# A change to a kernel

A Trainium2 kernel in raw Bass. Each change is traced through the code before it is run; then its result is given, and at the end why.

## The inputs

From the reference program:

~~~python
D_MODEL = 1024
BATCH = 1
SEQ = 512
DEPTH = 1
CHUNK = 64
D_MIX = D_MODEL
D_A = D_MIX // 2
D_B = D_MIX - D_A
H_A = 8
DH_A = D_A // H_A
H_B = 8
DH_B = D_B // H_B
SGU_BLOCK = 128
Q_BLOCK = 128
D_FF = 2816
N_SUB = 3
OFF_Z_A = 0
OFF_Q = 2 * D_A
OFF_K = OFF_Q + D_B
OFF_V = OFF_K + D_B
OFF_F = OFF_V + D_B
N_IN = OFF_F + H_B
EPS = 1e-6
NEG_INF = -1e30
_first_inputs = first_inputs
_narrow_inputs = first_inputs
D_MIX_2 = D_MODEL
D_RWKV = D_MIX_2 // 2
D_CONV = D_MIX_2 - D_RWKV
HEAD_SIZE = 64
N_HEADS = D_RWKV // HEAD_SIZE
LORA_W = 64
LORA_A = 64
LORA_G = 128
CONV_WIDTH = 31
D_SHIFT = 3 * D_RWKV + LORA_W + LORA_A + LORA_G
D_IN = D_SHIFT + 2 * D_CONV
RMS_EPS = 1e-6
GN_EPS = 64e-5
LN_EPS = 1e-5
DECAY_SCALE = math.exp(-0.5)
_first_inputs_2 = second_inputs
_narrow_inputs_2 = second_inputs
DEPTH_3 = 2
ROPE_THETA = 10000.0
A_HEADS = D_MODEL // 128
A_HEAD_DIM = 64
D_A_3 = A_HEADS * A_HEAD_DIM
IDX_HEADS = 8
IDX_DIM = 32
TOPK_MAX = 256
B_HEADS = D_MODEL // 256
def setup_inputs(seed=0):
    out = dict(first_inputs(seed))
    for name, value in second_inputs(seed + 1).items():
        if name != "x":
            out[name + "_2"] = value
    for name, value in third_inputs(seed + 2).items():
        if name != "x":
            out[name + "_3"] = value
    return out
def setup_inputs(seed=0):
    import zlib
    import numpy as np
    out = dict(_drawn_inputs(seed))
    spreads = {}
    factors = {'ffn1_norm_post_2': 2.754,
     'g_mix_3': 8.0,
     'lam_q1_3': 8.0,
     'lam_k1_3': 8.0,
     'lam_q2_3': 8.0,
     'lam_k2_3': 8.0,
     'g_subln_3': 25.296,
     'g_ffn_3': 8.0,
     'g_final_3': 8.881}
    for name, (base, spread) in spreads.items():
        noise = np.random.default_rng([zlib.crc32(name.encode()), seed]).standard_normal(out[name].shape)
        drawn = base * np.exp(spread * noise) if base else spread * noise
        out[name] = jnp.asarray(drawn.astype(out[name].dtype))
    for name, factor in factors.items():
        out[name] = (out[name] * factor).astype(out[name].dtype)
    return out
~~~

## The kernel

This version passes the check below. Parts that the changes do not touch are left out, as marked.

~~~python
from contextlib import ExitStack
import numpy as np
import concourse.bass as bass
from concourse import mybir
F32 = mybir.dt.float32
F32R = mybir.dt.float32r
BF16 = mybir.dt.bfloat16
ACT = mybir.ActivationFunctionType
ALU = mybir.AluOpType
AX = mybir.AxisListType.X
P = 128
S = 512
D = 1024
# ... lines 14 to 16 left out
NT = S // P
# ... lines 18 to 34 left out
    def add(self, name, k=1):
        self.n[name] = self.n.get(name, 0) + k
        return self.n[name]
class Chain:
    def __init__(self, eng, sem):
        self.eng, self.sem, self.n = eng, sem, 0
    def __call__(self, ins):
        self.n += 1
        ins.then_inc(self.sem, 1)
        self.eng.wait_ge(self.sem, self.n)
# ... lines 45 to 48 left out
    def until(self, n):
        self.eng.wait_ge(self.sem, n)
# ... lines 51 to 55 left out
def mix_sub(kind, name, pre, shift, post, layer=0):
    units = {
        "mix1": [("f1", 1), ("u1", 2), ("v1", 2), ("q1", 2), ("k1", 2), ("va1", 2)],
        "mix2": [("pc2", 4), ("lora2", 1), ("k2", 2), ("r2", 2), ("v2", 2)],
        "mix3": [(f"ik3_{layer}", 1), (f"iq3_{layer}", 1), (f"qa3_{layer}", 2), (f"ka3_{layer}", 2), (f"va3_{layer}", 2),
                 (f"qb3_{layer}", 2), (f"kb3_{layer}", 2), (f"vb3_{layer}", 2)],
    }[kind]
    return dict(kind=kind, name=name, pre=pre, shift=shift, post=post, layer=layer,
# ... lines 64 to 77 left out
def build_program(nc, T, plan):
    n_w = len(stream(plan))
    ctx = ExitStack()
    def sb(name, shape, dt=F32):
        return ctx.enter_context(nc.sbuf_tensor(name, shape, dt))
    with ctx:
        X = sb("X", [P, KD, S])
# ... lines 85 to 87 left out
        with nc.sbuf_tensor("A_HEAD", [P, 12, S], F32), nc.sbuf_tensor("AWH", [P, UNIT], F32R) as AWH, \
             nc.sbuf_tensor("AWL", [P, UNIT], F32R) as AWL:
            pass
        A = sb("A", [P, KF, S])
        R = sb("R", [P, S])
        R0 = sb("R0", [P, S])
        V = sb("V", [P, S])
        with nc.sbuf_tensor("DECAY", [P, S], F32R) as DECAY:
            pass
        SG = sb("SG", [P, 2, S])
        ONES = sb("ONES", [P, P])
        PV = sb("PV", [P, T["pv"].shape[1]])
        CV = sb("CV", [P, VECTORS * KD])
        CN = sb("CN", [P, T["cn"].shape[1]])
        sb("LINE", [P, 40])
        with nc.sbuf_tensor("EH", [P, KD, S], F32R) as EH, nc.sbuf_tensor("EL", [P, KD, S], F32R) as EL:
            pass
        E = sb("E", [P, 16, S])
        with nc.sbuf_tensor("HH", [P, KD, S], F32R) as HH, nc.sbuf_tensor("HL", [P, KD, S], F32R) as HL, \
             nc.sbuf_tensor("AH", [P, 2, 2, S], F32R) as AH, nc.sbuf_tensor("AL", [P, 2, 2, S], F32R) as AL:
            pass
        G = sb("G", [P, 24, S])
        ST = sb("ST", [P, 64])
        Y, SQ = A[:, 0:KD, :], A[:, KD:2 * KD, :]
        PS = [ctx.enter_context(nc.psum_tensor(f"PS{b}", [P, S], F32)) for b in range(8)]
# ... lines 113 to 117 left out
        cols, cn = T["cols"], T["cncols"]
        sems = {}
        def sem(name):
            if name not in sems:
                sems[name] = ctx.enter_context(nc.semaphore(name))
            return sems[name]
# ... lines 124 to 132 left out
        for s_, sub_ in enumerate(plan["subs"]):
# ... lines 134 to 137 left out
            w_ += sum(c for _, c in sub_["units"])
# ... lines 139 to 171 left out
        def ada_arrives(eng, a, i=0):
            if a < ADA_FIRST:
                eng.wait_ge(first_loaded[a], 16)
            else:
                n = a - ADA_FIRST
                eng.wait_ge(ada_loaded[n % ADA_SLOTS], 16 * (n // ADA_SLOTS + 1) + 16 // ADA_SLOTS * i)
        def out_wait(eng, t, n):
            if n < 2 * NT - 1:
                eng.wait_ge(out_done, t("out") + n + 1)
            else:
                eng.wait_ge(w_used, t("w"))
# ... lines 183 to 186 left out
        for s_, sub_ in enumerate(SUBS_):
# ... lines 188 to 191 left out
        def gains_arrive(eng, s):
            if s in MADE:
                eng.wait_ge(gains_ready, 2 * (MADE.index(s) + 1))
            else:
                eng.wait_ge(gains_loaded, 32 * (LOADED.index(s) + 1))
# ... lines 197 to 215 left out
        proj_evac, consts_ready = sem("proj_evac"), sem("consts_ready")
        IDENT = const("ident")
        def two_halves(x):
            flat = x.rearrange("p a s -> p (a s)")
            return [flat[:, 0:5 * S // 2], flat[:, 5 * S // 2:5 * S]]
# ... lines 221 to 237 left out
        def turn_plan(pairs, beside):
# ... lines 239 to 243 left out
            turns = [x for x in slots if x[0] == "turn"]
            last = {n: max(x for x, y in enumerate(turns) if y[1] == n) for n in range(len(pairs))}
            return slots, turns, last
        def turn_bank(t, slots, key):
            return PM[TURN_BANKS[(t("slots") + slots.index(key)) % 2]]
        def pe_attention(pe, t, pairs, before_scores=lambda n: None, before_turns=lambda: None, beside={}, add=None,
                         before_attend=lambda n: None, after_first=lambda: None):
            g0, e0 = t("pairs"), t("turns_done")
            slots, turns, last_turn = turn_plan(pairs, beside)
# ... lines 253 to 256 left out
            def additions(pair, x, i):
                added = pair["added"](x, i)
                for a, (left, right, c0) in enumerate(added):
                    last = nc.tensor.matmul(score_bank(x, i)[:, c0:c0 + right.shape[-1]], left, right, start=False,
# ... lines 261 to 285 left out
            def free_bank(key):
                s = slots.index(key)
# ... lines 288 to 292 left out
            def turn(n, k):
# ... lines 294 to 306 left out
                released.append((pt_evac, e0 + turns.index(("turn", n, k)) + 1))
            def attend(n):
# ... lines 309 to 316 left out
                for a, b in enumerate((0, 1, 3, 2)):
                    if b in needs:
                        pe.wait_ge(pt_evac, e0 + turns.index(("turn", n, needs[b])) + 1)
                    for x in heads:
                        rows = slice(64 * x, 64 * x + 64) if pair["two"] else slice(0, P)
                        last = nc.tensor.matmul(PM[BANK_O][rows, b * P:S], pair["v"](x, b),
                                                PT[:, x, K_AT[b]:K_AT[b] + S - b * P], start=a == 0, stop=a == NT - 1)
# ... lines 324 to 340 left out
            t.add("turns_done", len(turns))
        def act_attention(act, t, pairs, beside={}, between=lambda n: None, after_scores=lambda n: None):
            g0, e0 = t("pairs"), t("turns_done")
            slots, turns, last_turn = turn_plan(pairs, beside)
# ... lines 345 to 360 left out
            def copy_turned(n, k):
                if ("turn", n, k) not in slots:
                    return
                e = e0 + turns.index(("turn", n, k))
# ... lines 365 to 369 left out
                if len(to.shape) == 3:
# ... lines 371 to 384 left out
            t.add("turns_done", len(turns))
        def dve_attention(dve, t, pairs, chain, beside={}, between=lambda n: None, meanwhile=lambda n: None, weighed=lambda n: None):
            g0 = t("pairs")
            slots, turns, _ = turn_plan(pairs, beside)
# ... lines 389 to 441 left out
            t.add("turns_done", len(turns))
            dve.wait_ge(pv_evac, t("pairs"))
        def pe_bank(pe, t, j):
            if j >= 8:
                pe.wait_ge(proj_evac, t("proj") + j - 7)
            return j % 8
        TOKEN_BLOCKS = 3
        def pe_token_unit(pe, t, h, w, u, banks, free=lambda i: None, order=range(NT)):
            h["unit_arrives"](w + u)
            wh, wl = (x.rearrange("p (k c) -> p k c", k=4) for x in PLACE[w + u])
            for n, i in enumerate(order):
# ... lines 453 to 463 left out
        def act_token_blocks(act, t, used, evacuate, order=range(NT)):
            tokens = t.add("tokens", TOKEN_BLOCKS) - TOKEN_BLOCKS
            for n, i in enumerate(order):
# ... lines 467 to 493 left out
        def pool_mix1(pool):
# ... lines 495 to 498 left out
            pool.dma_start(WT1, T["sgu_w"]).then_inc(m1_loads, 16)
            for x, name in ((LNG, "ln_g"), (LNB, "ln_b"), (SGB, "sgu_b")):
                pool.dma_start(x, T[name]).then_inc(m1_loads, 16)
        def pe_mix1(pe, t, sub, h):
# ... lines 503 to 505 left out
            proj0 = t("proj")
            def gating_unit():
                pe.wait_ge(v_normed, 1)
                pe.wait_ge(wt_masked, 1)
                pe.wait_ge(proj_evac, proj0 + 17)
# ... lines 511 to 537 left out
            pe.wait_ge(proj_evac, t.add("proj", j))
# ... lines 539 to 553 left out
        def act_mix1(act, t, sub, h):
# ... lines 555 to 560 left out
            nc.scalar.activation(F2, F1, ACT.Abs).then_inc(proj_evac, 1)
            for n in (1, 2):
                done(n)
                for c in range(2):
                    m = 2 * (n - 1) + c
                    nc.scalar.activation(U1[:, m, :], PM[(1 + m) % 8][:], ACT.Gelu_apprx_tanh).then_inc(proj_evac, 1)
# ... lines 567 to 571 left out
            act_token_blocks(act, t, w + 5, lambda i: nc.scalar.activation(
                V1[:, i, :], PM[(5 + i) % 8][:], ACT.Gelu_apprx_tanh).then_inc(proj_evac, 1))
            split(w + 6)
            for n in (5, 6):
                done(n)
                for c in range(2):
                    m = 2 * (n - 5) + c
                    nc.scalar.activation(Q1[:, m, :], PM[(9 + m) % 8][:], ACT.Copy, scale=0.125).then_inc(proj_evac, 1)
# ... lines 580 to 583 left out
                    chain(nc.scalar.activation(ST1[:, :, 8], ST1[:, :, 7], ACT.Ln))
                    nc.scalar.activation(ST1[:, :, 8], ST1[:, :, 8], ACT.Exp, scale=-0.5).then_inc(ln_r0, 1)
                    chain(nc.scalar.activation(F2, F2, ACT.Exp, scale=-1.0))
                    nc.scalar.activation(F2, F2, ACT.Ln, bias=1.0).then_inc(lf_done, 1)
            for n in (7, 8):
                done(n)
                for c in range(2):
                    m = 2 * (n - 7) + c
                    nc.scalar.activation(K1[:, m, :], PM[(13 + m) % 8][:], ACT.Copy).then_inc(proj_evac, 1)
                split(w + n + 2)
            done(9)
            split(w + 11)
            for m in range(4):
                act.wait_ge(ya_ready, m + 1)
# ... lines 598 to 603 stand in the diff
                act.wait_ge(pv_evac, m + 1)
                nc.scalar.activation(SQ[:, m, :], YB1[:, m, :], ACT.Square).then_inc(sq_done, 1)
            def between(n):
                if n == -1:
                    h["rsqrt"](4, bank=PM[BANK_O])
                if n in (2, 3):
                    square(n - 2)
            act_attention(act, t, pairs_fox(), between=between)
            h["high"](Y, order=K_ORDER["mix1"], part=(0, 1, 2, 3))
            square(2)
            square(3)
            h["rsqrt"](4, bank=PM[1])
            h["high"](Y, order=K_ORDER["mix1"], part=(4, 5, 6, 7))
        def dve_mix1(dve, t, sub, h):
# ... lines 618 to 622 left out
            base = t("proj")
            for i in range(NT):
                dve.wait_ge(proj_evac, base + 6 + i)
# ... lines 626 to 652 left out
            chain(nc.vector.tensor_scalar(NCR, CN[:, 0:S], 0.0, None, ALU.mult))
# ... lines 654 to 666 left out
            t.add("proj", 21)
# ... lines 668 to 689 left out
        kinds_ = [sub_["kind"] for sub_ in plan["subs"]]
        QA3, KA3, VA3 = E[:, 0:4, :], E[:, 4:8, :], E[:, 8:12, :]
        QB3, KB3, VB3 = A[:, 0:4, :], A[:, 4:8, :], A[:, 12:16, :]
        PB3 = [[x[:, 0:3, :].rearrange("p a s -> p (a s)") for x in (E[:, 12:16, :], A[:, 16:19, :])], two_halves(G[:, 0:5, :])]
        IQ3, IK3, OB3 = A[:, 16:18, :], A[:, 18, :], G[:, 12:16, :]
        SC3 = A[:, 19:22, :].rearrange("p a s -> p (a s)")
        SC_AT = {1: 0, 2: 256, 3: 640}
        ROPE = {64: (G[:, 16, :], G[:, 17, :]), 32: (G[:, 18, :], G[:, 19, :])}
        TURN3 = [G[:, 20, :], G[:, 21, :], R0[:]]
        SIN3 = [V[:], R[:]]
        MK3 = G[:, 22:24, :].rearrange("p a s -> p (a s)").bitcast(BF16)
        W3 = sb("W3", [P, NT, 8])
        M8 = sb("M8", [P, 8])
        GLU_LAST = sb("GLU_LAST", [P, S + 30])
# ... lines 704 to 710 stand in the diff
        sub_squared, sub_summed, sub_read, sub_r0 = (sem(n) for n in ("sub_squared", "sub_summed", "sub_read", "sub_r0"))
        dots_done, dots_read, weighed, keys_taken = (sem(n) for n in ("dots_done", "dots_read", "weighed", "keys_taken"))
        lam_in, lam_sum, lam_exp = sem("lam_in"), sem("lam_sum"), sem("lam_exp")
        TOPK = 128
        MARK = -3.0e38
        LAM_INIT = [0.8 - 0.6 * float(np.exp(-0.3 * layer)) for layer in range(2)]
        N_PROJ3 = 28
        ROPED = [(0, 0, 32, IK3)] + [(1, c, 32, IQ3[:, c, :]) for c in range(2)]
        for first_unit, x_ in ((2, QA3), (8, QB3), (4, KA3), (10, KB3)):
            for m_ in range(4):
                ROPED.append((first_unit + m_ // 2, m_ % 2, 64, x_[:, m_, :]))
        ROPED.sort(key=lambda r: (r[0], r[1]))
        ROUNDS = [(i, n) for i in (1, 2, 3) for n in range(TOPK // 8)]
        DOTS = [(i, hd) for i in (1, 2, 3) for hd in range(8)]
        SLOTS3 = [(3, 1), (4, 0), (4, 1), (5, 0), (5, 1), (6, 0), (7, 0), (8, 0)]
        DOTS_AFTER = {x: DOTS[3 * n:3 * n + 3] for n, x in enumerate(SLOTS3)}
        TAKES = {4: 3, 5: 4, 6: 7, 7: 9, 8: 8, 9: 4, 10: 2, 11: 2, 12: 3, 13: 1}
# ... lines 728 to 733 stand in the diff
        for u_ in range(1, U3):
            for c_ in (0, 1):
                AUX3 += [("dots", d) for d in DOTS_AFTER.get((u_, c_), [])]
        BANK3 = {key: 6 + n % 2 for n, key in enumerate(AUX3)}
        PROJ3, n_ = {}, 0
        for u_ in range(U3):
            k_ = {0: 2, 6: 0, 7: 4, 12: 0, 13: 4}.get(u_, 2)
            PROJ3[u_] = list(range(n_, n_ + k_))
            n_ += k_
        assert n_ == N_PROJ3
        def pair_diff(hd):
            return dict(two=False, q=lambda i: QB3[:, hd, i * P:(i + 1) * P], k=lambda w: KB3[:, hd, 0:w],
                        added=lambda x, i: [(IDB[:], MKB[:], i * P)], scale=0.125, v=lambda x, k: VB3[:, k, hd * P:(hd + 1) * P],
                        dest=OB3[:, hd, :], minus=LAM[:, 7:8], p=PB3, floor=FLOOR[:, :, hd])
        def pair_dsa(m):
            return dict(two=True, q=lambda i: QA3[:, m, i * P:(i + 1) * P], k=lambda w: KA3[:, m, 0:w],
                        added=lambda x, i: [(IDB[:], MK3[:, SC_AT[i]:SC_AT[i] + (i + 1) * P] if i else MKB[:], 0)],
                        scale=0.125, v=lambda x, k: VA3[:, k, (2 * m + x) * 64:(2 * m + x + 1) * 64],
                        dest=Y[:, m, :], minus=None, p=PB3)
        PAIRS3 = [pair_diff(hd) for hd in range(4)] + [pair_dsa(m) for m in range(4)]
        SUB_AT = {6: (0,)}
        def bank3(j):
            return j % 6 if j < 24 else 4 + (j - 24 + 2) % 4
        pool_t = Tally()
        def pool_mix3(pool, name):
            w0, hl0 = starts[name]
            pool.wait_ge(hl_done, hl0)
# ... lines 761 to 771 stand in the diff
                pool.tensor_tensor(to, x, SIN3[n % 2], ALU.add).then_inc(roped, 1)
                pool.wait_ge(roped, n_all)
        def pe_mix3(pe, t, sub, h):
            w, proj0, turns0, dots0 = t("w"), t("proj"), t("turns"), t("dots")
            def bank(j):
                if bank3(j) >= 6:
                    pe.wait_ge(dots_read, dots0 + len(DOTS))
                elif j >= 6:
                    pe.wait_ge(proj_evac, proj0 + (j - 5 if j < 24 else bank3(j) + 19))
                return PM[bank3(j)]
            def aux(key):
                n = AUX3.index(key)
                if n >= 2:
                    kind, before = AUX3[n - 2]
                    if kind == "dots":
                        pe.wait_ge(dots_read, dots0 + DOTS.index(before) + 1)
# ... lines 788 to 792 left out
            def dot(d):
                i, hd = d
                if d == DOTS[0]:
                    pe.wait_ge(roped, turns0 + 3)
                r0 = 32 * (hd % 4)
                nc.tensor.matmul(aux(("dots", d))[:, 0:(i + 1) * P], IQ3[r0:r0 + 32, hd // 4, i * P:(i + 1) * P],
                                 IK3[r0:r0 + 32, 0:(i + 1) * P], start=True, stop=True).then_inc(dots_done, 1)
            def between(u):
                def after(c):
                    if u == 1 and c == 0:
                        t.add("iw")
                        pe.wait_ge(proj_evac, proj0 + 2)
# ... lines 805 to 813 left out
            for u in range(1, U3):
# ... lines 815 to 817 left out
                elif u not in TOKENS3:
                    h["unit_arrives"](w + u)
                    h["project"](w + u, [bank(j) for j in PROJ3[u]], between=between(u))
                elif u < 12 and TOKENS3[u][1] == 0:
                    for x in range(2):
                        pe_token_unit(pe, t, h, w + u, x, [bank3(j) for j in PROJ3[u + 1]], lambda i: bank(PROJ3[u + 1][i]))
                        between(u + x)(0)
            t.add("turns", len(ROPED))
            t.add("dots", len(DOTS))
            t.add("proj", N_PROJ3)
            t.add("keys_taken")
            last_banks = [bank3(j) for j in PROJ3[13]]
            pe_token_unit(pe, t, h, w + 12, 0, last_banks, lambda i: bank(PROJ3[13][i]))
            def before_scores(n):
                if n < 4:
                    pe.wait_ge(roped, t("turns") - 3 + n)
                if n == 0:
                    pe.wait_ge(proj_evac, proj0 + 22)
                if n == 4:
                    pe.wait_ge(keys_taken, t("keys_taken"))
            def last_values():
                pe_token_unit(pe, t, h, w + 12, 1, last_banks, order=(3, 0, 1, 2))
                pe.wait_ge(proj_evac, t("proj") - 3)
# ... lines 841 to 854 left out
                    pe.wait_ge(sub_root, t.add("sub_root"))
                    for j in range(4):
                        rows = slice(32 * j, 32 * j + 32)
                        last = nc.tensor.matmul(PM[j][:], IDENT[rows, 32 * j:32 * j + 1].to_broadcast([32, P]), R[rows, :],
                                                start=True, stop=True)
                    last.then_inc(sub_spread, 1)
            pe_attention(pe, t, PAIRS3, before_scores, before_turns=lambda: pe.wait_ge(proj_evac, t("proj")), beside=SUB_AT, add=sums_of_squares, before_attend=spread_roots,
                         after_first=last_values)
            t.add("w", U3)
            t.add("sub_y", 4)
            def freed(i):
                if i == 1:
                    pe.wait_ge(pv_evac, t("pairs"))
                if i in (2, 3):
# ... lines 869 to 875 stand in the diff
                    act.wait_ge(dots_done, n)
                    if n > 2:
                        act.wait_ge(weighed, n - 2)
                    nc.scalar.activation(SG[:, n % 2, 0:(i + 1) * P], PM[BANK3["dots", (i, hd)]][:, 0:(i + 1) * P],
                                         ACT.Relu, scale=float(32 ** -0.5)).then_inc(dots_read, 1)
            def token_blocks(u):
                act_token_blocks(act, t, w + u + 1, lambda i: nc.scalar.activation(
                    TOKENS3[u][0][:, i, :], PM[bank3(PROJ3[u][i])][:], ACT.Copy).then_inc(proj_evac, 1))
            for u in range(U3 - 1):
                if u in TOKENS3 and TOKENS3[u][1]:
                    token_blocks(u)
                    read_dots(u, 0)
                    split(w + u + 2)
                    continue
                read_dots(u, 0)
                act.wait_ge(w_used, w + u + 1)
                read_dots(u, 1)
                split(w + u + 2)
                for c, j in enumerate(PROJ3[u]):
                    ps = PM[bank3(j)]
                    if u == 0 and c == 1:
                        ins = nc.scalar.activation(IW3, ps[0:8, :], ACT.Copy, scale=float(8 ** -0.5))
                    else:
                        n = [(r[0], r[1]) for r in ROPED].index((u, c))
                        if turns0 + n >= 3:
# ... lines 901 to 906 stand in the diff
                if u == 1:
                    act.wait_ge(iw_turned, t.add("iw"))
                    nc.scalar.activation(W3[:].rearrange("p i h -> p (i h)"), PM[BANK3["weights", 0]][:, 0:8 * NT], ACT.Copy)\
                        .then_inc(iw_taken, 1)
# ... lines 911 to 916 stand in the diff
                nc.scalar.activation(SQ[:, j, :], OB3[:, j, :], ACT.Square).then_inc(sub_squared, 1)
            def sub_squares(n):
                for j in {4: (0, 1), 5: (2, 3)}.get(n, ()):
                    sub_square(j)
            def last_block(i):
                nc.scalar.activation(VB3[:, i, :], PM[bank3(PROJ3[13][i])][:], ACT.Copy).then_inc(proj_evac, 1)
            def beside_scores(n):
                if n == -1:
                    act.wait_ge(token_done, t("tokens") + 1)
                    last_block(3)
                if n == 7:
                    act.wait_ge(sub_read, t.add("sub_read"))
                    h["chain"](nc.scalar.activation(R0[:], V[:], ACT.Ln))
                    nc.scalar.activation(R0[:], R0[:], ACT.Exp, scale=-0.5).then_inc(sub_r0, 1)
# ... lines 931 to 949 left out
                if m == 5:
                    act.wait_ge(pv_done, g0 + 8)
            h["high"](Y, given=KD, order=K_ORDER["mix3"], ready=ready)
        def dve_mix3(dve, t, sub, h):
            w, split, chain = t("w"), h["split"], h["chain"]
            turns0, dots0, proj0, layer = t("turns"), t("dots"), t("proj"), sub["layer"]
            dve.wait_ge(m3_loads, 64 * t.add("m3"))
            lam = cols[f"lam{layer}"]
            nc.vector.tensor_tensor(LAM[:, 0:2], PV[:, lam:lam + 2], PV[:, lam + 2:lam + 4], ALU.mult).then_inc(lam_in, 1)
            g_sub = col(f"g_sub{layer}", 0)
            chain(nc.vector.tensor_scalar(g_sub, g_sub, 1.0 - LAM_INIT[layer], None, ALU.mult))
            rounds = list(ROUNDS)
            def rope(n, r):
# ... lines 963 to 970 stand in the diff
            def weigh(i, hd):
                n = dots0 + DOTS.index((i, hd)) + 1
                dve.wait_ge(dots_read, n)
                relu, weight = SG[:, n % 2, 0:(i + 1) * P], W3[:, i, hd:hd + 1]
                if hd == 0:
                    ins = nc.vector.tensor_scalar(scores(i), relu, weight, None, ALU.mult)
                else:
                    ins = nc.vector.scalar_tensor_tensor(scores(i), relu, weight, scores(i), ALU.mult, ALU.add)
                ins.then_inc(weighed, 1)
                dve.wait_ge(weighed, n)
                if hd == 7:
                    chain(nc.vector.memset(SC3[0:64, SC_AT[i] + i * P + 64:SC_AT[i] + (i + 1) * P], -BIG))
            def take(i, n):
# ... lines 984 to 990 left out
            for u in range(U3 - 1):
                for n, r in turns_of(u - 1):
# ... lines 993 to 997 left out
                if u == 1:
                    dve.wait_ge(lam_exp, t.add("lam"))
                    chain(nc.vector.tensor_tensor(LAM[:, 7:8], LAM[:, 3:4], LAM[:, 2:3], ALU.subtract))
                    chain(nc.vector.tensor_scalar(LAM[:, 7:8], LAM[:, 7:8], -LAM_INIT[layer], None, ALU.add))
# ... lines 1002 to 1004 left out
            t.add("proj", N_PROJ3)
            t.add("turns", len(ROPED))
            t.add("dots", len(DOTS))
# ... lines 1008 to 1040 left out
        NC2 = S // CH
# ... lines 1042 to 1047 left out
        GLU = A[:, 8:12, :].rearrange("p a s -> p (a s)")[:, 0:3 * (S + TAPS - 1)].rearrange("p (m s) -> p m s", m=3)
# ... lines 1049 to 1078 left out
        CHUNKS2 = 14
# ... lines 1080 to 1089 left out
        for m_ in range(4):
            pe_steps += [("t", m_, 0, par) for par in PARS]
            dve_steps += [("ml", m_, 1)] + [("t", m_, 0, par) for par in PARS]
            for l_ in range(1, 6):
# ... lines 1094 to 1119 left out
                dve_steps += [("inv", m_, l_, par) for par in PARS if l_ < 5] + [("t", m_, l_, par) for par in PARS]
# ... lines 1121 to 1139 left out
        step_at = {e: {k: n + 1 for n, k in enumerate(x)} for e, x in (("pe", pe_steps), ("act", act_steps), ("dve", dve_steps))}
        def stepper(eng, name):
            order = {"pe": pe_steps, "act": act_steps, "dve": dve_steps}[name]
            at = [0]
            def raise_(ins, *key, landed=True):
# ... lines 1145 to 1147 left out
                if landed and name != "pe":
                    eng.wait_ge(step_sem[name], at[0])
            def after(who, *key):
                eng.wait_ge(step_sem[who], step_at[who][key])
            return raise_, after
        def glu(m, n):
            return GLU[:, m, n:n + S] if m < 3 else GLU_LAST[:, n:n + S]
# ... lines 1155 to 1160 left out
        def tap(eng, m, n):
            src, weight = glu(m, n), col("conv_dw", 4 * n + m)
            if n == 0:
                return eng.tensor_scalar(C2[:, m, :], src, weight, col("conv_b", m), ALU.mult, ALU.add)
            return eng.scalar_tensor_tensor(C2[:, m, :], src, weight, C2[:, m, :], ALU.mult, ALU.add)
        def pool_mix2(pool):
            w0, hl0 = starts["m2"]
            pool.wait_ge(w_used, w0)
            pool.dma_start(LU2, T["lora_up"]).then_inc(m2_loads, 16)
            pool.dma_start(GU2, T["g_up"]).then_inc(m2_loads, 16)
            pool.dma_start(LEVELS[:, 0:7 * CH + 160], T["levels"]).then_inc(m2_loads, 16)
# ... lines 1172 to 1177 left out
        def pe_mix2(pe, t, sub, h):
            w, proj0 = t("w"), t("proj")
# ... lines 1180 to 1213 left out
            t.add("proj", CHUNKS2)
# ... lines 1215 to 1234 left out
        def pe_pairs(pe, raise_, after):
            mm = nc.tensor.matmul
            def products(m, a):
# ... lines 1238 to 1246 left out
                for b in range(2):
                    for n in range(NT):
                        for c, to in enumerate(CHUNK_ROWS):
                            tk = slice(n * P + c * CH, n * P + (c + 1) * CH)
                            for par, ro in enumerate(CHUNK_ROWS):
# ... lines 1252 to 1263 left out
            def x_products(m, l, par):
                after("dve", "ml", m, l)
                after("dve", *(("inv", m, l - 1, par) if l > 1 else ("t", m, 0, par)))
# ... lines 1267 to 1293 left out
            def read_queries(m):
# ... lines 1295 to 1299 left out
                for n in range(NT):
                    for par, to in enumerate(CHUNK_ROWS):
                        for c, rows in enumerate(CHUNK_ROWS):
                            last = mm(tile(fill(c)[to, :], n), tz(par, n, 0, rows), au(m, par, 2, n, rows), start=True, stop=True)
                raise_(last, "r", m)
            def local_values(m):
                for n in range(NT):
                    for part in range(2):
                        for par, to in enumerate(CHUNK_ROWS):
                            for c, rows in enumerate(CHUNK_ROWS):
# ... lines 1310 to 1312 left out
            def merges(m):
                after("act", "yl", m)
                for n in range(NT):
                    for x in range(3):
                        for par, to in enumerate(CHUNK_ROWS):
                            for c, rows in enumerate(CHUNK_ROWS):
# ... lines 1319 to 1322 left out
            def token_rows(m):
                after("dve", "hat", m)
                pe.wait_ge(shifted, CHUNKS2)
# ... lines 1326 to 1434 left out
        def act_mix2(act, t, sub, h):
# ... lines 1436 to 1439 left out
            def evacuate(u):
                for c in range(2):
                    q = 2 * (u - 4) + c
                    ac(chunk_of(q), PM[unit_banks(u)[c]][:], ACT.Copy, scale=OM2[:, mu_of(q):mu_of(q) + 1]).then_inc(proj_evac, 1)
            for u in range(U2):
# ... lines 1445 to 1479 left out
                    raise_(ac(R0[:], R0[:], ACT.Exp, scale=-0.5), "kk r0", landed=False)
                    after("pe", "kk")
                    for m in range(4):
                        last = ac(TMP2[m], B2[:, m, :], ACT.Identity, scale=col("k_a", m), bias=OM2[:, 14 + m:15 + m])
                    raise_(last, "t2", landed=False)
                    for m in range(4):
                        last = ac(RKB2[:, m * P:(m + 1) * P], const("blocks"), ACT.Copy, scale=col("r_k", m))
                    raise_(last, "rkb", landed=False)
                    raise_(ac(INV2, DEC2, ACT.Exp, scale=DECAY), "inverse")
                    raise_(ac(DEC2, DEC2, ACT.Exp, scale=-DECAY), "decays", landed=False)
                elif u == 9:
                    for m in range(4):
                        after("pe", "bonus", m)
# ... lines 1493 to 1498 stand in the diff
                return x.rearrange("p (n c t) -> p n c t", c=2, t=CH)[:, :, c, :]
            def local_values(m):
                after("dve", "r", m)
                for c in range(2):
                    last = ac(chunks(V2[:, m, :], c), fill(c)[:, 4 * CH:8 * CH].rearrange("p (n t) -> p n t", t=CH), ACT.Copy)
                raise_(last, "yl", m, landed=False)
            def merges(m):
                after("pe", "mg", m)
                for c, dest in enumerate((B2, KK2)):
                    last = ac(dest[:, m, :], fill(c)[:], ACT.Copy)
                raise_(last, "mg", m, landed=False)
            for m in range(4):
                for l in range(1, 6):
# ... lines 1512 to 1553 left out
        def dve_mix2(dve, t, sub, h):
# ... lines 1555 to 1574 left out
            def shift(u):
                for c in range(2):
                    q = 2 * (u - 4) + c
                    dest = chunk_of(q)
                    dve.wait_ge(proj_evac, t("proj") + q + 1)
                    v.scalar_tensor_tensor(dest[:, 1:], PM[unit_banks(u)[c]][:, 0:S - 1], col("mu", mu_of(q)), dest[:, 1:],
# ... lines 1581 to 1645 left out
            t.add("proj", CHUNKS2)
# ... lines 1647 to 1703 left out
            t.add("proj", -CHUNKS2)
            shift(U2 - 1)
            t.add("proj", CHUNKS2)
            masked(0, 1, 0)
            masked(0, 1, 1)
            for m in range(4):
# ... lines 1710 to 1714 left out
                for l in range(1, 6):
# ... lines 1716 to 1728 left out
                    if l == 4:
                        dve.wait_ge(shifted, CHUNKS2)
# ... lines 1731 to 1734 left out
                    for par in range(2):
                        after("pe", "t", m, l, par)
                        if l < 5:
                            grow(0, par, "inv", m, l, par)
# ... lines 1739 to 1760 left out
            raise_(v.tensor_tensor(C2, C2, MU2.unsqueeze(1).to_broadcast([P, 4, S]), ALU.subtract), "c centred", landed=False)
# ... lines 1762 to 1789 left out
        def pool_gains(pool, s):
# ... lines 1791 to 1794 left out
            for c, to in enumerate(GAINS[s]):
                pool.dma_start(to, T["row_" + name][:, S * c:S * c + S]).then_inc(gains_loaded, 16)
        def pool_mixers(pool):
            for s, sub in enumerate(plan["subs"]):
# ... lines 1799 to 1810 left out
        for s_, sub_ in enumerate(plan["subs"]):
            n_sub_hl += 2 * KD if s_ else KD
            starts[sub_["name"]] = (n_sub_w, n_sub_hl)
            n_sub_w += sum(c for _, c in sub_["units"])
# ... lines 1815 to 1818 left out
        def _(sp):
            sp.dma_start(PV[:], T["pv"]).then_inc(params, 16)
            sp.dma_start(ONES[:], T["ones"]).then_inc(params, 16)
            if plan["ada"]:
                for a in range(ADA_FIRST):
                    sp.dma_start(ada_raw(a), T["ada"][a]).then_inc(first_loaded[a], 16)
                    if a == 1:
                        sp.dma_start(X[:], T["x"].rearrange("(m p) s -> p m s", p=P)).then_inc(x_loaded, 16)
            else:
                sp.dma_start(X[:], T["x"].rearrange("(m p) s -> p m s", p=P)).then_inc(x_loaded, 16)
            def load(w, i=0):
                if w >= 2:
                    sp.wait_ge(w_lo, w - 1 + i)
                src = T["w"][bass.ds(w + i, 1), :, :].rearrange("o p n -> (o p) n")
                sp.dma_start(RAW[:, w % 2, :], src).then_inc(raw_loaded[w % 2], 16)
            load(0)
            sp.dma_start(CN[:], T["cn"]).then_inc(cn_loaded, 16)
# ... lines 1836 to 1841 left out
            for i in range(NT):
                sp.wait_ge(out_ready, 2 * i + 2)
                sp.dma_start(T["out"][i * P:(i + 1) * P, :], HG[:, i, :]).then_inc(stored, 16)
            sp.wait_ge(stored, 16 * NT)
        @block.gpsimd
        def _(pool):
            if plan["ada"]:
                def load_ada(a, i=0):
                    pool.wait_ge(ada_used, a - ADA_SLOTS + 1 + i)
                    src = T["ada"][bass.ds(a + i, 1), :, :].rearrange("o p n -> (o p) n")
# ... lines 1852 to 1857 left out
            pool.dma_start(XT, T["xn"].rearrange("(t p) d -> p t d", p=P)).then_inc(xn_loaded, 16)
            pool_mixers(pool)
        @block.tensor
        def _(pe):
# ... lines 1862 to 1871 left out
            def project(w, banks, first=False, between=lambda c: None):
                wh, wl = blocks(w)
                xh, xl = halves(t("layer"))
# ... lines 1875 to 1933 left out
            def part(src, w, i, tokens, begins, ends):
                wh, wl = (x.rearrange("p (k c) -> p k c", k=2) for x in PLACE[w])
                for c in range(2):
                    for n, (xh, xl) in enumerate(src):
                        last = mm3(PS[2 * i + c][:], xh[:, tokens], xl[:, tokens], wh[:, n, c * S:(c + 1) * S],
                                   wl[:, n, c * S:(c + 1) * S], begins and n == 0, ends and n == 1)
# ... lines 1940 to 1960 left out
            def enter(s):
# ... lines 1962 to 1964 left out
                for half in range(2):
                    cols_ = slice(256 * half, 256 * half + 256)
                    for n, banks in enumerate(units):
# ... lines 1968 to 2093 left out
            for s, sub in enumerate(plan["subs"]):
                if s == 0:
                    pe.wait_ge(cv_read, 1)
                else:
                    t.add("layer")
# ... lines 2099 to 2107 left out
        def _(act):
# ... lines 2109 to 2125 left out
            def norm_in(order, following=lambda: None):
                if t("norms"):
                    act.wait_ge(stat_done, t("norms"))
                for j, m in enumerate(order):
# ... lines 2130 to 2134 left out
            def gains(s):
                for c, to in enumerate(GAINS[s]):
                    act.wait_ge(gains_made, 2 * MADE.index(s) + c + 1)
                    src = (PS[1 + c] if plan["subs"][s]["kind"] == "mix1" else PS[c])
                    nc.scalar.activation(to, src[:], ACT.Copy).then_inc(gains_ready, 1)
            def boundary(s, sub):
                post, onward = sub["post"], s + 1 < len(plan["subs"])
                last_w = t("w")
                def square_out(i):
                    if i:
                        act.wait_ge(sqh_done, t("sqh") + 2 * i)
                    for c in range(2):
                        out_wait(act, t, 2 * i + c)
                        nc.scalar.activation(JUNK[0][:, c * S:(c + 1) * S], PS[2 * i + c][:], ACT.Square,
# ... lines 2149 to 2277 left out
            for s, sub in enumerate(plan["subs"]):
# ... lines 2279 to 2293 left out
        def _(dve):
# ... lines 2295 to 2311 left out
            def low(src, shift=None, order=range(KD)):
                def one(m):
                    dve.wait_ge(hh_done, hh0 + list(order).index(m) + 1)
# ... lines 2315 to 2383 left out
            def boundary(s, sub):
# ... lines 2385 to 2387 left out
                def gained(i):
                    if i == 0:
                        gains_arrive(dve, s)
                    for c in range(2):
                        dve.wait_ge(sqh_done, t("sqh") + 2 * i + c + 1)
                        nc.vector.scalar_tensor_tensor(HG[:, i, c * S:(c + 1) * S], PS[2 * i + c][:], factor, GAINS[s][c],
# ... lines 2394 to 2398 left out
                def add_out(i):
                    if not post:
                        for c in range(2):
                            out_wait(dve, t, 2 * i + c)
                            to = XT[:, i, c * S:(c + 1) * S]
# ... lines 2404 to 2414 left out
                def normed(i):
# ... lines 2416 to 2424 left out
                    for c in range(2):
                        nc.vector.scalar_tensor_tensor(HG[:, i, c * S:(c + 1) * S], XT[:, i, c * S:(c + 1) * S], stat(i, 6), GAINS[s][c],
# ... lines 2427 to 2484 left out
            def ada_sums(a, i=0):
# ... lines 2486 to 2493 left out
                for n, half in enumerate((4, 2, 1)):
# ... lines 2495 to 2530 left out
            for s, sub in enumerate(plan["subs"]):
# ... lines 2532 to 2545 left out
def more_vectors(a, v):
    v["fox_b"] = np.concatenate([a["fox_b_f"][0], np.zeros(P - 8, np.float32)])
    v["gnorm_a"] = a["gnorm_a_g"][0]
    v["gnorm_b"] = a["gnorm_b_g"][0]
    for to, n in (("mu", "shift_mu"), ("w0", "w0"), ("a0", "a0"), ("k_k", "k_k"), ("k_a", "k_a"), ("gn_w", "gn_w"),
                  ("gn_b", "gn_b"), ("conv_b", "conv_b"), ("conv_ln_w", "conv_ln_w"), ("conv_ln_b", "conv_ln_b")):
        v[to] = a[n + "_2"][0]
    v["r_k"] = a["r_k_2"][0].reshape(-1)
    v["conv_dw"] = a["conv_dw_2"][0].reshape(-1)
    none = np.zeros(P - 64, np.float32)
# ... lines 2556 to 2558 left out
def constants():
    q, k = np.arange(P)[:, None], np.arange(P)[None]
    return {"ident": np.eye(P, dtype=np.float32),
            "pick": np.tile(np.eye(8, 8, dtype=np.float32), (16, 1)) * (np.arange(P) % 32 < 8)[:, None].astype(np.float32),
            "blocks": (q // 64 == k // 64).astype(np.float32),
            "centre": (q == k) - (q // 64 == k // 64).astype(np.float32) / np.float32(64),
            "later": np.concatenate([k[:, :64] > q % 64, k[:, :64] >= q % 64], axis=1).astype(np.float32),
            "causal": np.where(k <= q, 0.0, -BIG).astype(np.float32),
            "chunked": np.where(k // 64 <= q // 64, 0.0, -BIG).astype(np.float32)}
def more_arrays(a, plan):
# ... lines 2569 to 2572 left out
    if "mix1" in kinds:
        out["ln_g"], out["ln_b"] = rows(a["sgu_ln_g"][0]), rows(a["sgu_ln_b"][0])
        out["sgu_w"] = np.ascontiguousarray(a["sgu_w"][0].transpose(2, 0, 1))
        b = a["sgu_b"][0].reshape(4, 2, P)
        out["sgu_b"] = np.ascontiguousarray(np.repeat(b, 64, axis=1).transpose(1, 0, 2).reshape(P, S))
    if "mix2" in kinds:
        out["lora_up"] = np.concatenate([a["w_up_2"][0], a["a_up_2"][0]])
        q, k = np.arange(P)[:, None], np.arange(P)[None]
        q, k = q % 64, k[:, :64]
        out["levels"] = np.concatenate([(q >> l + 1 == k >> l + 1) & (k >> l & 1 == 1) & (q >> l & 1 == 0)
                                        for l in range(6)] + [q == k] + [np.arange(P)[:, None] // 64 == np.arange(32)[None]]
                                       + [-1.0 * (np.arange(P)[:, None] % 32 == np.arange(P)[None] // 64)], axis=1).astype(np.float32)
        out["g_up"] = np.ascontiguousarray(a["g_up_2"][0])
    if "mix3" in kinds:
# ... lines 2587 to 2594 stand in the diff
    v = np.asarray(v).reshape(-1, P)
    return v.T
def channel_units(w):
    k, n = w.shape
    return w.reshape(k // P, P, n // (2 * P), 2, P).transpose(2, 1, 3, 0, 4).reshape(-1, P, UNIT)
def token_units(w):
    return w.reshape(2, 4, P, 4 * P).transpose(0, 2, 1, 3).reshape(2, P, UNIT)
def down_units(w):
    return w.reshape(-1, 2, P, D).transpose(0, 2, 1, 3).reshape(-1, P, UNIT)
def gate_up_units(gate, up):
    both = np.stack([gate.reshape(KD, P, KF, P), up.reshape(KD, P, KF, P)])
# ... lines 2606 to 2614 stand in the diff
    f, w = {}, a["w_in"][0]
    for i in range(2):
        f[f"f1{i}_gu"] = lambda i=i: gate_up_units(a["ffn_w_gate"][0, i], a["ffn_w_up"][0, i])
        f[f"f1{i}_down"] = lambda i=i: down_units(a["ffn_w_down"][0, i])
        g = a[f"ffn{i + 1}_w_gu_2"][0]
        f[f"f2{i}_gu"] = lambda g=g: gate_up_units(g[:, :FF], g[:, FF:])
        f[f"f2{i}_down"] = lambda i=i: down_units(a[f"ffn{i + 1}_w_down_2"][0])
        f[f"f3{i}_gu"] = lambda i=i: gate_up_units(a["w_gate_3"][i], a["w_up_3"][i])
        f[f"f3{i}_down"] = lambda i=i: down_units(a["w_down_3"][i])
        w3 = a["w_in_3"][i]
        at = 0
        for name, n in (("qa", 512), ("ka", 512), ("va", 512), ("iq", 256), ("ik", 32), ("iw", 8),
                        ("qb", 512), ("kb", 512), ("vb", 512)):
            part = w3[:, at:at + n]
            at += n
            if name == "ik":
                ik = part
            elif name == "iw":
                f[f"ik3_{i}"] = lambda ik=ik, iw=part: channel_units(
# ... lines 2634 to 2640 stand in the diff
    f["u1"] = lambda: channel_units(w[:, 0:512])
    f["v1"] = lambda: token_units(w[:, 512:1024])
    f["q1"] = lambda: channel_units(w[:, 1024:1536])
    f["k1"] = lambda: channel_units(w[:, 1536:2048])
    f["va1"] = lambda: token_units(w[:, 2048:2560])
    f["m1_out"] = lambda: out_units(a["w_out"][0], OUT_ORDER["mix1"])
    w2 = a["w_in_2"][0]
    f["r2"] = lambda: channel_units(w2[:, 0:512])
    f["k2"] = lambda: channel_units(w2[:, 512:1024])
    f["v2"] = lambda: channel_units(w2[:, 1024:1536])
    f["lora2"] = lambda: channel_units(w2[:, 1536:1792])
    pc = w2[:, 1792:2816].reshape(D, 2, 4, P).transpose(0, 2, 1, 3).reshape(D, D)
    f["pc2"] = lambda: channel_units(pc)
    f["m2_out"] = lambda: out_units(a["w_out_2"][0], OUT_ORDER["mix2"])
    return f
def vectors(a):
    v = {"eps": np.full(P, EPS, np.float32), "c": a["c"][0], "silu_c": np.zeros(D, np.float32), "b_ada": a["b_ada"][0]}
# ... lines 2658 to 2668 left out
def laid_out(a, plan):
# ... lines 2670 to 2677 left out
    for name, x in c.items():
        cncols[name] = at
        at += x.shape[1]
# ... lines 2681 to 2683 left out
    arrays = {"w": w, "pv": pv, "cn": cn, "ones": np.ones((P, P), np.float32),
              "x": np.ascontiguousarray(a["x"][0].T), "xn": np.ascontiguousarray(a["x"][0])}
    for name, row in (("ffn1_post", a["ffn1_norm_post_2"][0]), ("ffn2_post", a["ffn2_norm_post_2"][0]),
                      ("mix_post", a["mix_norm_post_2"][0]), ("g_final", a["g_final_3"])):
        arrays["row_" + name] = np.ascontiguousarray(np.broadcast_to(row, (P, D)))
# ... lines 2689 to 2692 left out
def launch_parts(a, plan, nc):
    arrays, cols, cncols = laid_out(a, plan)
    T = {n: nc.dram_tensor("in_" + n, x.shape, mybir.dt.from_np(x.dtype), kind="ExternalInput").ap()
         for n, x in arrays.items()}
    T["out"] = nc.dram_tensor("out_x", (S, D), F32, kind="ExternalOutput").ap()
    T["cols"], T["cncols"] = cols, cncols
    build_program(nc, T, plan)
# ... lines 2700 to 2708 left out
~~~

## The check

Each version is built for the chip and then run in the instruction-level simulator with its race detector on. The run must end, and the outputs must be finite and agree with the reference within bounds. A version can fail by a data race, a semaphore race, a deadlock, NaN or inf, wrong values, a read of memory that it has not written, or a refusal by the build. The simulator fills memory that was never written with NaN and refuses most reads of bytes that still belong to an earlier tile.

## Change 1, to the kernel above

~~~diff
--- before.py
+++ after.py
@@ -598,6 +598,7 @@
                 nc.scalar.activation(SQ[:, m, :], YA1[:, m, :], ACT.Square).then_inc(sq_done, 1)
             act_token_blocks(act, t, w + 11, lambda i: nc.scalar.activation(
                 VA1[:, i, :], PM[(17 + i) % 8][:], ACT.Copy).then_inc(proj_evac, 1), (3, 0, 1, 2))
+            t.add("proj", 21)
             t.add("w", 11)
             split(w + 12)
             def square(m):
@@ -704,7 +705,7 @@
         LAM = sb("LAM", [P, 8])
         IW3 = A[0:8, 19, :]
         SWAP = [(i + 16) % 32 for i in range(32)]
-        m3_loads, swapped, roped = (sem(n) for n in ("m3_loads", "swapped", "roped"))
+        m3_loads, swapped, roped, moved = (sem(n) for n in ("m3_loads", "swapped", "roped", "moved"))
         iw_turned, iw_taken = sem("iw_turned"), sem("iw_taken")
         sub_y, sub_root, sub_spread = sem("sub_y"), sem("sub_root"), sem("sub_spread")
         cos_done, sin_done = sem("cos_done"), sem("sin_done")
@@ -728,6 +729,12 @@
         TAKES_LATE = {0: 1, 1: 2, 2: 2}
         U3 = 14
         TOKENS3 = {6: (VA3, 0), 7: (VA3, 1), 12: (VB3, 0), 13: (VB3, 1)}
+        def swap_done(eng, layer, n):
+            of_size = sum(r[2] == ROPED[n][2] for r in ROPED[:n + 1]) + layer * sum(r[2] == ROPED[n][2] for r in ROPED)
+            if ROPED[n][2] == 64:
+                eng.wait_ge(moved, 64 * of_size)
+            else:
+                eng.wait_ge(swapped, of_size)
         def turns_of(u):
             return [(n, r) for n, r in enumerate(ROPED) if r[0] == u]
         AUX3 = [("lambda", 0), ("weights", 0)]
@@ -761,11 +768,11 @@
             pool.wait_ge(w_used, w0)
             for to, n in zip(ROPE[64] + ROPE[32], ("cos64", "sin64", "cos32", "sin32")):
                 pool.dma_start(to, T[n]).then_inc(m3_loads, 16)
-            n = pool_t.add("m3")
-            pool.wait_ge(m3_loads, 64 * n)
+            layer = pool_t.add("m3") - 1
+            pool.wait_ge(m3_loads, 64 * (layer + 1))
             for n, (_, c, size, to) in enumerate(ROPED):
                 x, n_all = TURN3[n % 3], pool_t.add("turns")
-                pool.wait_ge(swapped, n_all)
+                swap_done(pool, layer, n)
                 pool.tensor_tensor(x, x, ROPE[size][0], ALU.mult).then_inc(cos_done, 1)
                 pool.wait_ge(cos_done, n_all)
                 pool.wait_ge(sin_done, n_all)
@@ -869,7 +876,7 @@
                     pe.wait_ge(sub_y, t("sub_y") - (2 if i == 2 else 0))
             return (0, 2, 3, 1), freed
         def act_mix3(act, t, sub, h):
-            w, split, turns0, dots0 = t("w"), h["split"], t("turns"), t("dots")
+            w, split, turns0, dots0, proj0 = t("w"), h["split"], t("turns"), t("dots"), t("proj")
             def read_dots(u, c):
                 for i, hd in DOTS_AFTER.get((u, c), []):
                     n = dots0 + DOTS.index((i, hd)) + 1
@@ -901,6 +908,12 @@
                             act.wait_ge(roped, turns0 + n - 2)
                         ins = nc.scalar.activation(TURN3[n % 3], ps[:], ACT.Copy)
                     ins.then_inc(proj_evac, 1)
+                for n, r in turns_of(u):
+                    if r[2] == 64:
+                        act.wait_ge(proj_evac, proj0 + PROJ3[u][r[1]] + 1)
+                        act.wait_ge(roped, turns0 + n - 1)
+                        for p in range(0, P, 32):
+                            act.dma_start(SIN3[n % 2][p:p + 32], TURN3[n % 3][p ^ 32:(p ^ 32) + 32]).then_inc(moved, 16)
                 if u == 0:
                     act.wait_ge(lam_sum, t.add("lam"))
                     nc.scalar.activation(LAM[:, 2:4], PM[BANK3["lambda", 0]][:, 0:2], ACT.Exp).then_inc(lam_exp, 1)
@@ -911,6 +924,7 @@
             t.add("w", U3)
             t.add("turns", len(ROPED))
             t.add("dots", len(DOTS))
+            t.add("proj", N_PROJ3)
             g0 = t("pairs")
             def sub_square(j):
                 act.wait_ge(pv_evac, g0 + j + 1)
@@ -963,8 +977,9 @@
                 dve.wait_ge(proj_evac, proj0 + PROJ3[r[0]][r[1]] + 1)
                 if turns0 + n >= 2:
                     dve.wait_ge(roped, turns0 + n - 1)
-                nc.vector.stream_shuffle(SIN3[n % 2], TURN3[n % 3], SWAP).then_inc(swapped, 1)
-                dve.wait_ge(swapped, turns0 + n + 1)
+                if r[2] == 32:
+                    nc.vector.stream_shuffle(SIN3[n % 2], TURN3[n % 3], SWAP).then_inc(swapped, 1)
+                swap_done(dve, layer, n)
                 nc.vector.tensor_tensor(SIN3[n % 2], SIN3[n % 2], ROPE[r[2]][1], ALU.mult).then_inc(sin_done, 1)
             def scores(i):
                 return SC3[:, SC_AT[i]:SC_AT[i] + (i + 1) * P]
@@ -1493,6 +1508,7 @@
                         raise_(ac(BV2[m], PM[BONUS_BANK[m]][:], ACT.Copy), "bonus", m, landed=False)
             split(w + U2 + 1)
             t.add("w", U2)
+            t.add("proj", CHUNKS2)
             def take(to, src, *key):
                 raise_(ac(to, src, ACT.Copy), *key, landed=False)
             def chunks(x, c):
@@ -2587,8 +2603,8 @@
         for n in (64, 32):
             inv = np.float32(10000.0) ** (-np.arange(0, n, 2, dtype=np.float32) / np.float32(n))
             row = np.arange(P)
-            angle = (np.arange(S, dtype=np.float32)[:, None] * inv[None]).T[row % n // 32 * 16 + row % 16]
-            sign = np.where(row % 32 < 16, -1.0, 1.0).astype(np.float32)[:, None]
+            angle = (np.arange(S, dtype=np.float32)[:, None] * inv[None]).T[row % (n // 2)]
+            sign = np.where(row % n < n // 2, -1.0, 1.0).astype(np.float32)[:, None]
             out[f"cos{n}"], out[f"sin{n}"] = np.cos(angle), np.sin(angle) * sign
     return out
 def columns(v):
@@ -2606,9 +2622,6 @@
     return both.transpose(3, 2, 0, 1, 4).reshape(KF, P, UNIT)
 def out_units(w, order):
     return down_units(w.reshape(KD, P, D)[order].reshape(D, D))
-def halves_met(w):
-    k, n = w.shape
-    return w.reshape(k, n // 64, 2, 2, 16).transpose(0, 1, 3, 2, 4).reshape(k, n)
 def padded(w, n):
     return np.concatenate([w, np.zeros((w.shape[0], n - w.shape[1]), w.dtype)], axis=1)
 def matrices(a):
@@ -2634,7 +2647,6 @@
                     np.concatenate([ik, ik, ik, ik, padded(iw, P)], axis=1))
             else:
                 lay = token_units if name in ("va", "vb") else channel_units
-                part = halves_met(part) if name in ("qa", "ka", "qb", "kb") else part
                 f[f"{name}3_{i}"] = lambda part=part, lay=lay: lay(part)
         f[f"m3{i}_out"] = lambda i=i: out_units(a["w_out_3"][i], OUT_ORDER["mix3"])
     f["f1"] = lambda: channel_units(padded(w[:, 2560:2568], 2 * P))
~~~

### Trace

1. The diff, hunk by hunk.
   - act_mix1: `t.add("proj", 21)` on the Scalar tally.
   - Semaphores: new `moved`.
   - `swap_done`: waits `moved` at 64 per size-64 turn, else `swapped` per size-32 turn.
   - pool_mix3: takes `layer` from the tally; its `swapped` wait becomes `swap_done`.
   - act_mix3: new `proj0`; four DMAs per size-64 turn, from `TURN3[n % 3]` to `SIN3[n % 2]`, each raising `moved` by 16; `t.add("proj", N_PROJ3)` after the loop.
   - dve_mix3: the shuffle remains for size 32 only; the wait becomes `swap_done`.
   - act_mix2: `t.add("proj", CHUNKS2)`.
   - Host: new angle and sign rows for the rope tables; `halves_met` is removed.

2. Host layout. Is the new pairing consistent? For n=64 the angle row is `row % 32` and the sign is negative for `row % 64 < 32`. The move writes block p from block `p ^ 32`: 0 from 32, 32 from 0, 64 from 96, 96 from 64, which is a half-swap inside each 64-row head. Both queries and keys lose `halves_met`, so their products stay consistent. For n=32 the rows are `row % 16`, with sign by `row % 32 < 16`; the old formulas reduce to the same (`row % 32 // 32 * 16` is 0). `SWAP` still fits. This closes.

3. Tallies. Does Scalar's `proj0` match the count on `proj_evac`? Mix1 gives 1 + 4 + 4 + 4 + 4 + 4 = 21, mix2 gives `CHUNKS2` = 14, and mix3 gives 28, the numbers that the Vector tally adds. The added lines follow the uses of `proj` that are printed in the Scalar functions. Within mix3, `PROJ3[u]` numbers evacuations in issue order: unit 0 has 0,1; unit 1 has 2,3; unit 2 has 4,5; unit 7 has 12 to 15 (8 to 11 are units 4 and 5, with 6,7 in unit 3); unit 8 has 16,17. So for u=2, c=0 the wait is `proj0 + 5`, met by that very copy. This makes the DMA wait for completion of the Scalar copy, which is necessary since the DMA does not run in that engine's pipeline. Closed.

4. Counts in `swap_done`. `ROPED` sorted: n=0 is IK3 (unit 0), n=1,2 are IQ3 (unit 1), n=3,4 unit 2, 5,6 unit 3, 7,8 unit 4, 9,10 unit 5, 11 to 18 units 8 to 11. There are 3 of size 32 and 16 of size 64. Layer 0: n=0 waits `swapped` 1, n=2 waits 3; n=3 waits `moved` 64, n=4 waits 128, n=18 waits 1024. Layer 1: n=0 waits `swapped` 4, n=3 waits `moved` 64·17 = 1088, n=18 waits 2048. Each turn has `range(0, P, 32)`, four DMAs of 16, so 64. Totals agree. Pool's `layer` is 0 then 1, with `m3_loads` at 64 then 128, as before.

5. Could Scalar's new roped wait deadlock? At n=3 it asks `turns0 + 2`, at n=4 `turns0 + 3`, at n=18 `turns0 + 17`. For n=4 that is turn 2, of unit 1, which Vector treats in its own iteration u=2 (`turns_of(u - 1)`). Its inputs were evacuated by Scalar at u=1, and Scalar has already issued `read_dots(2, ·)` before reaching this wait. No printed line makes turn 2 depend on anything Scalar issues later. Lines 993 to 997 of the Vector loop are left out, so the interleaving with the weighing is not fully visible; no cycle appears in what is printed.

6. Slot reuse. Does a DMA overwrite `SIN3[n % 2]` early? For n=4 the slot is `SIN3[0]`, last read by Pool's add for turn 2, and `roped >= turns0 + 3` covers it. For n=3 the slot is `SIN3[1]`, last read in turn 1, covered by `turns0 + 2`. `TURN3[n % 3]` is refilled only after `roped` at `turns0 + n - 2`, meaning turn n-3 is complete. These bounds hold provided the `moved` wait really stands for landed data.

7. Does it? Question: can DMAs of two turns be in flight together on `moved`? In unit 2 Scalar first evacuates both c=0 and c=1, then enters `for n, r in turns_of(u)`.
   - n=3: waits `proj0 + 5` and `roped >= 2`, issues four DMAs into `SIN3[1]`.
   - n=4: waits `proj0 + 6` and `roped >= 3`, issues four DMAs into `SIN3[0]`.
   
   `roped >= 3` says turns 0, 1, 2 have finished. Turn 3 is what consumes the first four DMAs, and it raises `roped` to 4. Scalar never waits on `moved` itself. So nothing orders the completion of turn 3's DMAs before the issue of turn 4's.

8. The waits. Vector for n=3 does `wait_ge(moved, 64)`, and so does Pool. With eight DMAs outstanding, the increments of turn 3's and turn 4's moves can arrive mixed: some of turn 4's in place of some of turn 3's meet the wait with part of `SIN3[1]` not landed. Could the same Scalar queue order them? The Trainium skill's DMA page says completion is not FIFO per issuing engine, and that two DMAs in flight sharing one semaphore let a later one's early engine increments fill an earlier count; it asks for one semaphore per in-flight slot. So the queue does not close it. There is even a double buffer here, two `SIN3` slots, on one semaphore, whereas `raw_loaded[w % 2]` keeps one per slot.

9. Does some other wait close it? `roped` trails by one turn too many, `proj_evac` concerns the copies only, and Vector's own `roped >= turns0 + n - 1` before `swap_done` concerns turn n-2. The pattern recurs at n=5/6 and on: `roped >= turns0 + n - 1` always permits turn n-1 to be outstanding. When the wait passes early, Vector multiplies half-landed `SIN3[1]` while the DMA writes it, and Pool multiplies `TURN3[0]` in place while the DMA still reads it; that data race is a consequence of the ambiguous wait.

10. Remaining places. The DMAs are SBUF to SBUF, fp32 on both sides, issued from ACT, with dim 0 stepping 32 rows, no transpose and no cast. Sources are fully written by the Scalar copy and destinations are written before Vector reads. No new SBUF space is taken. These are legal.

11. Weighing. Layout, counts, slots and operand legality hold. The fault met first is the wait `moved >= 64 * of_size`, satisfiable by increments of the next turn's moves, present from the first size-64 pair in unit 2, with the data races behind it. The forecast is a semaphore race.

Verdict before the run: it fails with a semaphore race (chance of passing: 10 in 100).

### Result

The version failed with a semaphore race.

~~~text
SemaphoreRace: DVE (I-21678) waits for semaphore $182 moved >= 64, which can be met by Activation (I-17413) (incremented it to 16), Activation (I-17414) (incremented it to 32), Activation (I-17415) (incremented it to 48), Activation (I-17416) (incremented it to 64) and also by Activation (I-17416) (incremented it to 64), Activation (I-17419) (incremented it to 80), Activation (I-17420) (incremented it to 96), Activation (I-17421) (incremented it to 112): on hardware the wait may pass after either.
~~~

## Trying a fix

Steps 7 and 8 found it: the wait is `moved >= 64` for turn 3, and the increments to 80, 96 and 112 belong to turn 4's moves. The repair is one semaphore per `SIN3` slot, with `swap_done` counting only turns of that slot.

~~~diff
--- before.py
+++ after.py
@@ -706,5 +706,6 @@
         IW3 = A[0:8, 19, :]
         SWAP = [(i + 16) % 32 for i in range(32)]
-        m3_loads, swapped, roped, moved = (sem(n) for n in ("m3_loads", "swapped", "roped", "moved"))
+        m3_loads, swapped, roped = (sem(n) for n in ("m3_loads", "swapped", "roped"))
+        moved = [sem(f"moved{n}") for n in range(2)]
         iw_turned, iw_taken = sem("iw_turned"), sem("iw_taken")
         sub_y, sub_root, sub_spread = sem("sub_y"), sem("sub_root"), sem("sub_spread")
@@ -731,9 +732,11 @@
         TOKENS3 = {6: (VA3, 0), 7: (VA3, 1), 12: (VB3, 0), 13: (VB3, 1)}
         def swap_done(eng, layer, n):
-            of_size = sum(r[2] == ROPED[n][2] for r in ROPED[:n + 1]) + layer * sum(r[2] == ROPED[n][2] for r in ROPED)
-            if ROPED[n][2] == 64:
-                eng.wait_ge(moved, 64 * of_size)
+            size = ROPED[n][2]
+            alike = [m for m, r in enumerate(ROPED) if r[2] == size and (size == 32 or m % 2 == n % 2)]
+            count = layer * len(alike) + alike.index(n) + 1
+            if size == 64:
+                eng.wait_ge(moved[n % 2], 64 * count)
             else:
-                eng.wait_ge(swapped, of_size)
+                eng.wait_ge(swapped, count)
         def turns_of(u):
             return [(n, r) for n, r in enumerate(ROPED) if r[0] == u]
@@ -914,5 +917,5 @@
                         act.wait_ge(roped, turns0 + n - 1)
                         for p in range(0, P, 32):
-                            act.dma_start(SIN3[n % 2][p:p + 32], TURN3[n % 3][p ^ 32:(p ^ 32) + 32]).then_inc(moved, 16)
+                            act.dma_start(SIN3[n % 2][p:p + 32], TURN3[n % 3][p ^ 32:(p ^ 32) + 32]).then_inc(moved[n % 2], 16)
                 if u == 0:
                     act.wait_ge(lam_sum, t.add("lam"))
~~~

Turn n+2 issues its moves only after `roped` shows turn n done, hence after both the Vector and Pool waits for turn n. Each slot has eight size-64 turns a layer, so counts run 64 to 512, then 576 to 1024. One more semaphore is used. The remaining risks are the left-out Vector lines beside Scalar's new `roped` wait, and a wrong Scalar `proj` tally or host table hidden so far; both look sound in print. Chance of passing: 87 in 100.

The patched version passed the check.

The run confirms that the two counters leave no ambiguous wait and that the doubts named in the forecast did not stop the check; the patched version was not run on a chip. The patch cures the fault: moves of neighbouring turns may still be in flight together, the 64-row layout stays, and the price is one more semaphore. No hunk was tested alone, so the Scalar `proj` tally and the host tables are not proven separately.

## Why change 1 failed

The deciding rule is on the Trainium skill's DMA page: one semaphore per in-flight slot, because a later DMA's per-engine increments can fill an earlier DMA's count.

Before the change, Vector raised `swapped` by its own shuffle and waited for it before going on, so a single counter was exact.

On a chip the results could be wrong: Vector could multiply a partly landed `SIN3[1]` and Pool could overwrite `TURN3[0]` while a move still reads it (not run).

The trace in hindsight. The forecast was right, and by the real cause. Steps 7 and 8 decided it, and they hold. One clause is too wide: step 3 says that `PROJ3[u]` numbers evacuations in issue order, but in unit 13 block 3, numbered 27, is evacuated first (`last_block(3)`); no turn belongs to unit 13, so the counts used for the moves stand. Step 10 has dim 0 stepping 32 rows, but it covers 32 rows at a step of one row. Its clause that destinations are written before Vector reads is false for change 1, since the early wait of steps 8 and 9 lets Vector read first; it holds only with an exact wait. Recounted: 21, 14 and 28 for `proj_evac`; 3 turns of size 32 and 16 of size 64; 1024, 1088 and 2048 on the single `moved`.

Step 5 rested on the unprinted part of the Vector loop; the patched version keeps the same `roped` waits and ended, so that doubt closes for the simulator. The data races of step 9 follow from the early wait; the check found none in the patched version.

To carry over. When an engine instruction that fills a double-buffered slot is replaced by DMAs, check whether the issue of turn n's DMAs is ordered after turn n-1's increments, or after every wait that counts them; if it is ordered after neither, then on a single semaphore for both slots a wait that counts only up to turn n-1's increments is ambiguous.
